# A change to a kernel

A Trainium2 kernel in raw Bass. Each change is traced through the code before it is run; then its result is given, and at the end why.

## The inputs

From the reference program:

~~~python
D_MODEL = 2048
BATCH = 1
SEQ = 256
DEPTH = 1
MEM_LEN = 256
MIX_W = D_MODEL
LRU_W = MIX_W // 4
LRU_BLOCKS = 4
LRU_CONV = 4
LRU_C = 8.0
ML_W = 3 * MIX_W // 8
ML_HEADS = 4
ML_DH = ML_W // ML_HEADS
ML_QKV_BLOCK = 4
ML_CONV = 4
ML_CHUNK = 128
MO_W = MIX_W - LRU_W - ML_W
MO_HEADS = 6
MO_DH = MO_W // MO_HEADS
MOBA_BLOCK = 256
MOBA_TOPK = 3
MOBA_Q_CHUNK = 16
XA_HEADS = 4
XA_DH = 128
XA_W = XA_HEADS * XA_DH
RMS_EPS = 1e-6
LN_EPS = 1e-5
NEG_INF = -1e30
SPLIT_SIZES = (LRU_W, LRU_W, ML_W, ML_W, ML_W, ML_HEADS, ML_HEADS, MO_W, MO_W, MO_W, MO_W)
IN_COLS = sum(SPLIT_SIZES)
SPLIT_POINTS = tuple(int(v) for v in np.cumsum(SPLIT_SIZES)[:-1])
DEPTH_2 = 2
GRID_W = 64
CTX_LEN = 256
N_MIXERS = 2
N_POOL_LAYERS = (DEPTH_2 + N_MIXERS - 1) // N_MIXERS
N_MLA_LAYERS = DEPTH_2 // N_MIXERS
POOL_WIDTH = D_MODEL
POOL_GROUPS = 4
POOL_GROUP_DIM = POOL_WIDTH // POOL_GROUPS
POOL_WINDOWS = (2, 4, 8, 16)
MLA_HEADS = 16
Q_LORA_RANK = 512
KV_LORA_RANK = 512
Q_BLOCK = 128
def setup_inputs(seed=0):
    out = dict(first_inputs(seed))
    for name, value in second_inputs(seed + 1).items():
        if name != "x":
            out[name + "_2"] = value
    return out
def setup_inputs(seed=0):
    import zlib
    import numpy as np
    out = dict(_drawn_inputs(seed))
    spreads = {}
    factors = {'mix_norm_g': 2.87,
     'lru_ba': 8.0,
     'lru_bx': 8.0,
     'ml_conv_b': 5.031,
     'ml_bi': 64.0,
     'ml_norm_g': 7.864,
     'xa_norm_g': 8.0,
     'mem_norm_g': 8.0,
     'ada_b_2': 3.274,
     'pool_b_grp_2': 8.0,
     'mla_q_norm_2': 3.429}
    for name, (base, spread) in spreads.items():
        noise = np.random.default_rng([zlib.crc32(name.encode()), seed]).standard_normal(out[name].shape)
        drawn = base * np.exp(spread * noise) if base else spread * noise
        out[name] = jnp.asarray(drawn.astype(out[name].dtype))
    for name, factor in factors.items():
        out[name] = (out[name] * factor).astype(out[name].dtype)
    return out
~~~

## The kernel

This version passes the check below. Parts that the changes do not touch are left out, as marked.

~~~python
from contextlib import ExitStack
import numpy as np
import concourse.bass as bass
from concourse import mybir
F32 = mybir.dt.float32
F32R = mybir.dt.float32r
ACT = mybir.ActivationFunctionType
ALU = mybir.AluOpType
AX = mybir.AxisListType
P = 128
T = 256
D = 2048
KD = D // P
GW = 512
KC = 4
# ... lines 16 to 18 left out
class Product:
    def __init__(self, name, w, chunks, groups, tiles, seqs, kind, k_groups=1, stride=GW, width=None, pack=None,
                 half=0, src="xs", dest=None, col0=0, korder=None, banks=8, first=None):
        self.name, self.w = name, w
        self.chunks = chunks
        self.groups = groups
        self.tiles = tiles
        self.seqs = seqs
        self.kind = kind
        self.stride = stride
        self.width = width or tiles * P
        self.pack = pack
        self.half = half
        self.src = src
        self.dest = dest
        self.col0 = col0
        self.korder = korder or list(range(chunks))
        self.banks = banks
        self.first = first
        self.primed = 0
        self.two_sums = kind == "sum1"
RINGS = {8: [0, 1, 2, 3, 5, 6, 7], 5: [0, 1, 2, 3, 7], 6: [0, 1, 2, 3, 6, 7], 4: [0, 1, 2, 3]}
def plan(steps):
    chunk = tile = turn = 0
    banks = 8
    count = {"dve": 0, "act": 0}
    last = {}
    for p in steps:
        p.chunk0, p.tile0 = chunk, tile
        p.freed = "act" if p.kind in ("copy1", "copy2", "grp", "gain1", "gain2") else "dve"
        p.free0 = count[p.freed]
# ... lines 50 to 52 left out
        if p.banks != banks:
            turn, banks = 0, p.banks
        if p.first is not None:
            turn = p.first
        for i in range(p.groups):
            for n in range(p.tiles):
                if p.banks == 2:
                    bank = 2 * (i % 2) + n // 2
                    count[p.freed] += 1
                    p.bank[i, n], p.bank_wait[i, n] = bank, None if n % 2 else last.get(bank)
# ... lines 63 to 68 left out
                p.bank[i, n], p.bank_wait[i, n] = bank, last.get(bank)
                last[bank] = (p.freed, count[p.freed])
    return chunk
VECTORS = [
# ... lines 73 to 87 left out
    of = {
        "mem_g": a["mem_norm_g"][0], "mix_g": a["mix_norm_g"][0], "c": a["c_2"][0], "c_ctx": a["c_ctx_2"],
        "lru_conv_w": a["lru_conv_w"][0], "xa_g": a["xa_norm_g"][0], "final_g": a["final_norm_g"],
        "pre0": a["pre_norm_2"][0], "ada_b0": a["ada_b_2"][0], "ada_b1": a["ada_b_2"][1], "pre1": a["pre_norm_2"][1],
        "post0": a["post_norm_2"][0], "post1": a["post_norm_2"][1], "pool_b": a["pool_b_grp_2"][0],
        "pool_s": a["pool_scale_2"][0], "ml_conv_w": a["ml_conv_w"][0], "ml_conv_b": a["ml_conv_b"][0],
# ... lines 94 to 103 left out
LX, LZ, U, O, Z, G = 40, 44, 48, 54, 60, 66
XAK, XAV = 32, 36
CT0 = 16
YT0 = 32
KT, KTOK = 67, 73
MIXED = [16 + n for n in range(16)] + [67, 68, 69, 70, 48, 49, 50, 51]
# ... lines 110 to 112 left out
class Steps:
    def __init__(self, sem, order):
        self.sem, self.order, self.done = sem, {key: n + 1 for n, key in enumerate(order)}, 0
        self.chain = None
    def inc(self, ins, *key):
        self.done += 1
        assert self.order[key] == self.done, (key, self.order[key], self.done)
        ins.then_inc(self.sem, 1)
        if self.chain:
            self.chain.wait_ge(self.sem, self.done)
    def wait(self, eng, *key):
        eng.wait_ge(self.sem, self.order[key])
def build(nc, a, out):
    w_in, w_out = a["w_in"][0], a["w_out"][0]
    wq, wkv, wo = a["xa_wq"][0], a["xa_wkv"][0], a["xa_wo"][0]
# ... lines 128 to 136 stand in the diff
    xo = Product("xo", wo, 1, 4, 4, 1, "add1", src="ps", dest=0, banks=6)
    pu = [Product(f"pu{g}", pw_in, 4, 1, 4, 2, "copy2", dest=("pool_u", g), col0=g * GW, banks=6) for g in range(4)]
    pg = [Product(f"pg{g}", a["pool_w_grp_2"][0][g], 1, 1, 4, 2, "grp", src="ps", dest=("y", 4 * g), banks=6) for g in range(4)]
    pgate = [Product(f"pgate{g}", pw_in, 4, 1, 4, 2, "gate2", dest=("y", 4 * g), col0=D + g * GW, banks=6) for g in range(4)]
    po = Product("po", pw_out, 4, 4, 4, 2, "gain2", src="mixed", dest=("y", 0), korder=[3, 2, 1, 0], banks=6)
    ckv = Product("ckv", mw_in, 4, 1, 4, 2, "copy2", dest=("y", 4), col0=GW, banks=6)
    kr = Product("kr", mw_in, 4, 1, 1, 2, "copy2", dest=("kr", 0), col0=2 * GW, width=64, pack="twice", banks=6)
# ... lines 144 to 150 left out
    uq = [Product(f"uq{j}", mw_uq, 1, 1, 3, 1, "copy1", half=1, width=384, pack="heads", col0=384 * j, dest=Q_SETS[j % 2], banks=4)
          for j in range(8)]
    ukv = [Product(f"ukv{j}", mw_ukv, 1, 1, 4, 2, "copy2", src="ps", col0=GW * j, dest=KV_SETS[j % 2], banks=4) for j in range(8)]
    mo = Product("mo", mw_out, 4, 4, 2, 1, "token", width=GW, banks=4)
    pool_chain = [pu[3], pu[2], pg[3], pu[1], pg[2], pu[0], pg[1], pgate[3], pg[0], pgate[2], pgate[1], pgate[0], po]
    products = [kv, win_a, win_b, win_c, mixa, mixo, xq, xo] + pool_chain + [cq, mg01, mg2, ckv, kr, mg3]
    for j in range(8):
# ... lines 158 to 168 stand in the diff
    STRIP0, STRIP1, FIRST_ROWS = 28, 76, 64
    SPARSE[po] = {(i, j): 2 if (i, j) < (3, 2) else 0 for i in range(4) for j in range(4)}
    UNITS, unit = {}, 0
    for p in products:
        for key in [(p.name, i, j) for i in range(p.groups) for j in range(p.chunks)]:
            n = SPARSE[p].get(key[1:], 0) if p in SPARSE else ada.get(p, 0)
            UNITS[key] = list(range(unit, unit + n))
# ... lines 176 to 179 left out
    ctx = ExitStack()
    with ctx:
        def sb(name, shape, dt=F32):
            return ctx.enter_context(nc.sbuf_tensor(name, shape, dt))
        def sem(name):
            return ctx.enter_context(nc.semaphore(name))
        all_steps = []
        def steps(name, order):
            st = Steps(sem(name), order)
            all_steps.append((name, st))
            return st
        BIG = sb("big", [P, NB, T])
# ... lines 192 to 204 left out
        PV = sb("vectors", [P, 3 * P])
        place = vector_places()
        V = {name: PV[:, place[name]:place[name] + n] for name, n in VECTORS}
        MODS = sb("modulations", [P, 6, KD])
        SC = sb("silu_c", [P, 2, KD])
        ident = sb("ident", [P, P])
        ones = sb("ones", [P, P])
        RST = sb("rstd", [P, T])
        small = sb("small", [P, 64])
        CQ_BIAS = sb("latent_query_bias", [P, 4])
        EPS = small[:, 60:61]
        EPSLN = small[:, 61:62]
        EPSSQ = small[:, 62:63]
        PB = [ctx.enter_context(nc.psum_tensor(f"bank{i}", [P, 512], F32)) for i in range(8)]
        raw_ready = [[sem(f"raw_ready{n}{h}") for h in range(2)] for n in range(2)]
        hi_ready, lo_ready, chunk_done, tile_done = sem("hi_ready"), sem("lo_ready"), sem("chunk_done"), sem("tile_done")
        dve_freed, act_freed = sem("bank_freed_dve"), sem("bank_freed_act")
        gate_ready, resid = sem("gate_ready"), sem("residual_step")
        ada_loaded = [sem("ada_loaded0"), sem("ada_loaded1")]
        ada_summed, rows_moved, rows_turned = sem("ada_summed"), sem("ada_rows_moved"), sem("ada_rows_turned")
        gate_rows_in = sem("gate_rows_in")
        ada_link = sem("ada_link")
        strips_done, strip_columns = sem("ada_strips_done"), sem("strip_columns")
# ... lines 228 to 234 stand in the diff
        def spare(n):
            return XSF[:, n // 2, n % 2, T:2 * T]
        SMALL = PSF[:, :, :, :].rearrange("p k a t -> p (k a t)")
        blockmask, mlmask = spare(19)[:, 0:P], spare(19)[:, P:2 * P]
        block = ctx.enter_context(nc.Block())
        def sp_chunk(sp, p, i, j):
            c = p.chunk0 + p.chunks * i + j
            slot = c % 2
            cols = slice(p.col0 + p.stride * i, p.col0 + p.stride * i + p.width)
            for h in range(2):
                if c >= 2:
                    sp.wait_ge(lo_ready, 2 * (c - 2) + h + 1)
                row = (p.korder[j] * KC + 2 * h) * P
                src = p.w[row:row + 2 * P, cols].rearrange("(k p) n -> p k n", p=P)
                sp.dma_start(RAW[:, slot, 2 * h:2 * h + 2, 0:p.width], src).then_inc(raw_ready[slot][h], 16)
# ... lines 250 to 256 left out
        def sp_unit(sp, u):
            part, us = u % 8, u % 2
            if u >= 2 and in_strips(u - 2):
                sp.wait_ge(strips_done, (u - 2 - STRIP0) // 2 + 1)
            elif u >= 2:
                sp.wait_ge(ada_link, links(u - 1))
            layer, m = divmod(u // 8, 12)
            src = a["ada_w_2"][layer, 2 * part * P:2 * (part + 1) * P, GW * m:GW * (m + 1)]
            sp.dma_start(ARAW[:, us], src.rearrange("(k p) n -> p k n", p=P)).then_inc(ada_loaded[us], 16)
# ... lines 266 to 279 left out
        def act_high(act, p, i, j):
            c = p.chunk0 + p.chunks * i + j
            slot = c % 2
            for h in range(2):
                act.wait_ge(raw_ready[slot][h], 16 * (c // 2 + 1))
                if c >= 2:
                    act.wait_ge(chunk_done, 2 * (c - 2) + h + 1)
                ks = slice(2 * h, 2 * h + 2)
                for view in packed(p):
                    ins = nc.scalar.activation(view(HI[:, slot, ks, :], False), view(RAW[:, slot, ks, :], True), ACT.Copy)
                ins.then_inc(hi_ready, 1)
        def dve_low(dve, p, i, j):
            c = p.chunk0 + p.chunks * i + j
            slot = c % 2
            for h in range(2):
                dve.wait_ge(hi_ready, 2 * c + h + 1)
                ks = slice(2 * h, 2 * h + 2)
                for view in packed(p):
                    ins = nc.vector.tensor_sub(view(LO[:, slot, ks, :], False), view(RAW[:, slot, ks, :], True),
                                               view(HI[:, slot, ks, :], False).bitcast(F32))
                ins.then_inc(lo_ready, 1)
# ... lines 301 to 305 left out
        def dest_ap(p, i, n):
# ... lines 307 to 310 left out
            if isinstance(p.dest, tuple):
                where, t0 = p.dest
# ... lines 313 to 325 left out
        def act_evac(act, p, i, only=None):
            for n in range(p.tiles) if only is None else [only]:
                if p.kind == "copy1":
                    wait_tile(act, p, i, n)
                    nc.scalar.activation(dest_ap(p, i, n), PB[p.bank[i, n]][:, 0:T], ACT.Copy).then_inc(act_freed, 1)
                elif p.kind == "copy2":
# ... lines 332 to 334 left out
                    if p.dest[0] == "pool_u":
                        if p.dest[1] < 3:
                            act.wait_ge(split_lo, splits[f"pp{p.dest[1] + 1}"] + n + 1)
                        src = src.rearrange("p (s t) -> p s t", s=2)
                        d = d[:, :, 8:8 + T]
                    nc.scalar.activation(d, src, ACT.Copy).then_inc(act_freed, 1)
                elif p.kind == "grp":
# ... lines 342 to 345 left out
                    nc.scalar.activation(dest_ap(p, i, n), PB[p.bank[i, n]][:, :], ACT.Identity,
                                         bias=PBS[:, k:k + 1], scale=V["pool_s"][:, k:k + 1]).then_inc(act_freed, 1)
                elif p.kind == "gain2":
# ... lines 349 to 352 left out
                    for q in range(2):
                        nc.scalar.activation(d[:, q * T:(q + 1) * T], bank[:, q * T:(q + 1) * T], ACT.Copy,
                                             scale=MODS[:, 4 + q, k:k + 1])
                    if k >= 3:
                        po_dve.wait(act, "s", k - 2)
                    nc.scalar.activation(ACC2 if k == 0 else SQ2[k % 2], bank[:, :], ACT.Square).then_inc(act_freed, 1)
# ... lines 359 to 368 left out
        def dve_evac(dve, p, i, only=None):
            for n in range(p.tiles) if only is None else [only]:
                d = dest_ap(p, i, n)
                if p.kind == "sum1":
                    wait_tile(dve, p, i, n)
                    both = PB[p.bank[i, n]][:, :].rearrange("p (s t) -> p t s", s=2)
                    nc.vector.tensor_reduce(d, both, AX.X, ALU.add).then_inc(dve_freed, 1)
                if p.kind == "gate1":
                    dve.wait_ge(gate_ready, p.gate0 + p.tiles * i + n + 1)
                    nc.vector.tensor_tensor(d, d, PB[p.bank[i, n]][:, 0:T], ALU.mult).then_inc(dve_freed, 1)
                elif p.kind == "add1":
                    wait_tile(dve, p, i, n | 1 if p.banks == 2 else n)
                    nc.vector.tensor_tensor(d, own_half(p, PB[p.bank[i, n]], n), d, ALU.add).then_inc(dve_freed, 1)
                elif p.kind == "root1":
                    wait_tile(dve, p, i, n)
                    nc.vector.tensor_tensor(d, PB[p.bank[i, n]][:, 0:T], RM if p is kv else RST[:, :], ALU.mult).then_inc(dve_freed, 1)
                elif p.kind == "latent1":
                    wait_tile(dve, p, i, n)
                    bank = PB[p.bank[i, n]]
                    nc.vector.tensor_copy(CQ_BIAS[:, n:n + 1], bank[:, T:T + 1])
                    nc.vector.tensor_tensor(d, bank[:, 0:T], RX, ALU.mult).then_inc(dve_freed, 1)
                elif p.kind == "gate2":
                    dve.wait_ge(gate_ready, p.gate0 + n + 1)
                    nc.vector.tensor_tensor(GT(p, n), GT(p, n), PB[p.bank[i, n]][:, :], ALU.mult).then_inc(dve_freed, 1)
                    dve.wait_ge(dve_freed, p.free0 + n + 1)
                    nc.vector.tensor_tensor(d, GT(p, n), d, ALU.mult).then_inc(resid, 1)
        def dve_unit(dve, u):
# ... lines 396 to 402 left out
            for k in range(2):
                for v in range(sides):
                    if (part == 0 or u == STRIP1) and k == 0:
                        ins = nc.vector.tensor_scalar(ACC[:, v], ARAW[:, us, k], SC[:, v, 2 * part:2 * part + 1], None, ALU.mult)
                    else:
                        dve.wait_ge(ada_link, links(u) + sides * k + v + 1 - sides)
                        ins = nc.vector.scalar_tensor_tensor(ACC[:, v], ARAW[:, us, k],
                                                             SC[:, v, 2 * part + k:2 * part + k + 1], ACC[:, v],
                                                             ALU.mult, ALU.add)
                    ins.then_inc(ada_link, 1)
        def dve_ada(dve, p, i, j):
            for u in UNITS[p.name, i, j]:
                if not in_strips(u):
                    dve_unit(dve, u)
        ZC = ACC[:, :, :].rearrange("p a t -> p (a t)")[:, 0:16 * 43].rearrange("p (k c) -> p k c", c=43)
        def dve_strip_columns(dve):
            dve.wait_ge(ada_summed, sums_before(STRIP0 // 8 + 1))
            nc.vector.memset(ZC, 0.0).then_inc(strip_columns, 1)
            dve.wait_ge(strip_columns, 1)
            for v in range(2):
                nc.vector.tensor_copy(ZC[:, :, 11 + 12 * v:12 + 12 * v], SC[:, v, :].unsqueeze(2)).then_inc(strip_columns, 1)
            nc.vector.tensor_tensor(SUM4[:, :], ident[:, 0:24], ident[:, 32:56], ALU.add).then_inc(strip_columns, 1)
            for n in range(2):
                dve.wait_ge(strip_columns, 4 + n)
                nc.vector.tensor_tensor(SUM4[:, :], SUM4[:, :], ident[:, 64 + 32 * n:88 + 32 * n], ALU.add).then_inc(strip_columns, 1)
# ... lines 428 to 460 left out
        def act_rows(act, turn):
# ... lines 462 to 465 left out
            nc.scalar.activation(ROWS[turn][0:rows_, :], PB[4][0:rows_, :], ACT.Copy).then_inc(rows_moved, 1)
# ... lines 467 to 471 left out
        def pool_gate_rows(pool):
            pool.wait_ge(chunk_done, 2 * (mg3.chunk0 + mg3.chunks))
            for q in range(4):
                bias = a["ada_b_2"][1:2, 2 * D + GW * q:2 * D + GW * (q + 1)]
                gain = a["post_norm_2"][1:2, GW * q:GW * (q + 1)]
                pool.dma_start(GATE_BIAS[q], halves(bias).to_broadcast([P, 2, T])).then_inc(gate_rows_in, 16)
                pool.dma_start(GATE_GAIN[q], halves(gain).to_broadcast([P, 2, T])).then_inc(gate_rows_in, 16)
# ... lines 479 to 495 left out
        def pe_block(pe, p, i, j, n, k):
# ... lines 497 to 500 left out
            first, last = j == 0 and k == 0, j == p.chunks - 1 and k == KC - 1
# ... lines 502 to 519 left out
        def pe_chunk(pe, p, i, j, slab=None):
            c = p.chunk0 + p.chunks * i + j
            for h in range(2):
                pe.wait_ge(lo_ready, 2 * c + h + 1)
                for n in range(p.tiles):
                    if j == 0 and h == 0:
                        pe_bank(pe, p, i, n)
                    for k in (2 * h, 2 * h + 1):
                        ins = pe_block(pe, p, i, j, n, k)
                    if n == p.tiles - 1:
                        ins.then_inc(chunk_done, 1)
                    elif h == 1 and j == p.chunks - 1:
                        ins.then_inc(tile_done, 1)
            if slab is not None:
                pe_modulation(pe, slab)
# ... lines 535 to 576 left out
        def slab_after(p, i, j):
            done = [u for u in UNITS[p.name, i, j] if (u % 2 == 0 if in_strips(u) else u % 8 == 7 or u == STRIP0 - 1)]
            return done[0] if done else None
# ... lines 580 to 600 left out
        def act_product(act, p, former=None, last=True):
            for i in range(p.groups):
                for j in range(p.chunks):
                    if unprimed(p, i, j):
                        act_high(act, p, i, j)
                    if j == 0 and i:
                        act_evac(act, p, i - 1)
                    elif j == 0 and former:
                        act_evac(act, former, former.groups - 1)
            if last:
                act_evac(act, p, p.groups - 1)
        def dve_product(dve, p, former=None):
            for i in range(p.groups):
                for j in range(p.chunks):
                    if unprimed(p, i, j):
                        dve_low(dve, p, i, j)
                    if former and i == 0 and j == 0:
                        dve_evac(dve, former, former.groups - 1)
                    if p is win_a and i and j == 0:
                        dve_evac(dve, win_a, i - 1)
                    dve_ada(dve, p, i, j)
        def pe_product(pe, p, ready=None):
            for i in range(p.groups):
                for j in range(p.chunks):
                    if i == 0 and ready:
                        ready(pe, j)
# ... lines 627 to 636 stand in the diff
            act.wait_ge(loaded[h], 16)
            return nc.scalar.activation(rows[:, h], rows[:, h], ACT.Square, accum_out=sums[:, h:h + 1])
        def row_diagonal(diag, sums, h):
            return nc.vector.tensor_scalar(diag[:, h * P:(h + 1) * P], ident[:, :], sums[:, h:h + 1], None, ALU.mult)
        def src_tiles(n, k, count=1):
            t0, st = n["src"]
# ... lines 643 to 647 left out
        def act_norm_high(act, n, first=0, last=None):
            for k in range(first, n["nk"] if last is None else last):
                act.wait_ge(hf_ready, n["hf0"] + k + 1)
                if n["shift"] is None:
                    nc.scalar.activation(n["dst"](k, 0), hf_tile(n, k), ACT.Copy).then_inc(xh_ready, 1)
                else:
                    nc.scalar.activation(n["dst"](k, 0), hf_tile(n, k), ACT.Identity, bias=n["shift"](k)).then_inc(xh_ready, 1)
        def dve_operand(dve, n, first, last):
            def low(k):
                dve.wait_ge(xh_ready, n["xh0"] + k + 1)
                hf, hi, lo = hf_tile(n, k), n["dst"](k, 0).bitcast(F32), n["dst"](k, 1)
                if n["shift"] is None:
                    nc.vector.tensor_sub(lo, hf, hi).then_inc(xs_ready, 1)
                else:
                    nc.vector.scalar_tensor_tensor(lo, hf, n["shift"](k), hi, ALU.add, ALU.subtract).then_inc(xs_ready, 1)
# ... lines 663 to 665 left out
                nc.vector.scalar_tensor_tensor(hf_tile(n, k), src_tiles(n, k), n["gain"](k), n["rst"],
                                               ALU.mult, ALU.mult).then_inc(hf_ready, 1)
# ... lines 668 to 694 left out
        sc_act = sem("silu_c_sigmoid")
        def dve_setup(dve):
            setup.inc(nc.vector.memset(ones[:, :], 1.0), "ones")
            setup.inc(nc.vector.memset(EPS, RMS_EPS), "eps")
            setup.inc(nc.vector.memset(EPSLN, LN_EPS), "epsln")
            setup.inc(nc.vector.memset(EPSSQ, RMS_EPS * RMS_EPS), "epssq")
            setup.inc(nc.vector.memset(PICK[:, :], 0.0), "pick0")
            setup.wait(dve, "pick0")
            setup.inc(nc.vector.memset(PICK[:, 31:32], 1.0), "pick1")
# ... lines 704 to 716 stand in the diff
            setup.wait(pe, "ones")
            for i in range(2):
                for j in range(4):
                    if i == 0:
                        front_dve.wait(pe, "lm", j)
                    pe_chunk(pe, kv, i, j, slab_after(kv, i, j))
                    if (i, j) == (0, 2):
                        front_dve.wait(pe, "am", 3)
# ... lines 725 to 734 stand in the diff
            act.dma_start(PV[:, :], a["vectors"]).then_inc(vec_in, 16)
            act.dma_start(ident[:, :], a["ident"]).then_inc(ident_in, 16)
            act.wait_ge(vec_in, 16)
            for v, name in enumerate(("c", "c_ctx")):
# ... lines 739 to 795 stand in the diff
                act.dma_start(spare(16 + n)[0:4, :], a["sel"][:, n * T:(n + 1) * T]).then_inc(sel_in, 16)
            act.dma_start(blockmask, a["blockmask"]).then_inc(blocks_in, 16)
            act.dma_start(mlmask, a["mlmask"]).then_inc(mask_in, 16)
            for n, w in enumerate(("ml_wq", "ml_wk", "ml_wv")):
                act.dma_start(MW[:, n], a[w][0].rearrange("(t g) i o -> (g i) t o", g=32)).then_inc(mw_in, 16)
            act_product(act, win_b, last=False)
# ... lines 802 to 824 stand in the diff
            dve_low(dve, kv, 0, 1)
# ... lines 826 to 835 stand in the diff
            assert place["c"] == CCOL and place["c_ctx"] == CCOL + 16
            setup.wait(dve, "silu")
            dve_low(dve, kv, 0, 2)
# ... lines 839 to 868 stand in the diff
            dve_evac(dve, win_b, 0)
# ... lines 870 to 878 stand in the diff
            sp_chunk(sp, kv, 0, 1)
# ... lines 880 to 896 stand in the diff
        stages = {"pe": 0, "act": 0, "dve": 0}
        def stage_end(eng, me):
            stages[me] += 1
            eng.drain().then_inc(ends[me], 1)
# ... lines 901 to 905 left out
        def dve_log1p(dve, st, y, t, z, z2, out_):
# ... lines 907 to 916 left out
            last = "h17"
            for c in (15, 13, 11, 9, 7, 5, 3):
                st.wait(dve, last)
                last = f"h{c}"
                st.inc(v.scalar_tensor_tensor(t, t, 1.0 / c, z2, ALU.add, ALU.mult), last)
            st.wait(dve, last)
# ... lines 923 to 926 left out
        mw_in = sem("ml_w_in")
# ... lines 928 to 931 left out
        gb_in = sem("gate_bias_in")
# ... lines 933 to 952 left out
        def act_lru_tap(act, b):
            lru_tap.inc(nc.scalar.activation(xc(b), tile(LX + b), ACT.Identity, bias=V["lru_conv_b"][:, b:b + 1],
                                             scale=V["lru_conv_w"][:, 12 + b:13 + b]), "c3", b)
# ... lines 956 to 961 left out
            lru_dve.inc(v.scalar_tensor_tensor(sp4, spz, 2.0, spt, ALU.mult, ALU.add), "sp")
# ... lines 963 to 1009 left out
        split_hi, split_lo = sem("split_high"), sem("split_low")
# ... lines 1011 to 1016 left out
        def act_split(act, name, k, src, dst):
            nc.scalar.activation(dst, src, ACT.Copy).then_inc(split_hi, 1)
# ... lines 1019 to 1032 left out
        fg_in, sel_in, lw_in = sem("forget_rows_in"), sem("sel_in"), sem("lru_w_in")
# ... lines 1034 to 1038 left out
        def act_rates(act):
            s = nc.scalar.activation
            mg_dve.wait(act, "bm")
            mg_act.inc(s(rows(25).rearrange("p (c l) -> p c l", c=2), rB.rearrange("p (c l) -> p c l", c=2), ACT.Exp,
                         scale=-1.0), "em")
# ... lines 1044 to 1132 left out
        def act_ml_tap(act, i):
            ml_tap.inc(nc.scalar.activation(UCT(i), tile(U + i), ACT.Identity, bias=V["ml_conv_b"][:, i:i + 1],
                                            scale=V["ml_conv_w"][:, 18 + i:19 + i]), "c3", i)
# ... lines 1136 to 1186 left out
        units = [(h, c) for h in range(4) for c in range(2)]
# ... lines 1188 to 1477 left out
        def pe_middle(pe):
# ... lines 1479 to 1483 left out
            for c in range(8):
                i, j = divmod(c, 2)
                pe_chunk(pe, mixa, i, j, slab_after(mixa, i, j))
                pe_moba(pe, c)
        def act_middle(act):
            for c in range(24):
                i, j = divmod(c, 4)
                if c == 0:
# ... lines 1492 to 1504 stand in the diff
        def dve_middle(dve):
            for c in range(24):
                i, j = divmod(c, 4)
                if c == 0:
# ... lines 1509 to 1519 stand in the diff
            dve_moba(dve, 8)
            dve_evac(dve, mixa, 3)
        def slopes(n):
# ... lines 1523 to 1526 left out
        dist_in = sem("distances_in")
# ... lines 1528 to 1537 left out
        exp_table = sem("exp_table")
# ... lines 1539 to 1556 left out
        def pe_cross(pe):
# ... lines 1558 to 1574 left out
            for h in range(HEADS):
                pe.wait_ge(dve_freed, xq.free0 + h + 1)
# ... lines 1577 to 1586 left out
        def act_cross(act):
# ... lines 1588 to 1601 left out
            def high(h):
                cr_pe.wait(act, "o", h)
                act_split(act, "xo", h, cr_out(h)[:, 0:T], cr_operand(h, 0))
            s(small[:, 63:64], EPS, ACT.Exp).then_inc(exp_table, 1)
# ... lines 1606 to 1618 left out
        def dve_cross(dve):
# ... lines 1620 to 1631 left out
            def low(h):
                dve_split(dve, "xo", h, cr_out(h)[:, 0:T], cr_operand(h, 1), cr_operand(h, 0))
# ... lines 1634 to 1660 left out
        def pe_moba(pe, c):
# ... lines 1662 to 1686 left out
            def output(h):
# ... lines 1688 to 1690 left out
                else:
                    mb_act.wait(pe, "v", 2)
                for kt in range(2):
                    ins = pe.matmul(PB[7][:, 0:T], tile(MV[h])[:, kt * P:(kt + 1) * P], MP(h)[:, kt, :],
# ... lines 1695 to 1701 stand in the diff
                scores(0)
            elif c == 1:
                turn_values(2)
                scores(1)
# ... lines 1706 to 1715 left out
        def act_moba(act, c):
# ... lines 1717 to 1721 left out
            def exponentials(h):
# ... lines 1723 to 1725 left out
                for qt in range(2):
                    mb_act.inc(s(ML(h)[:, qt, :], ML(h)[:, qt, :], ACT.Exp, bias=mb_stat(h)[:, qt:qt + 1], scale=scale_o,
                                 accum_out=mb_stat(h)[:, 2 + qt:3 + qt]), "e", h, qt)
            def probs(h):
                mb_pe.wait(act, "t", h)
                if h >= 2:
# ... lines 1732 to 1737 stand in the diff
                values(0)
                values(1)
                exponentials(0)
            elif c == 2:
# ... lines 1742 to 1798 left out
        def dve_mods(dve, l, turn):
# ... lines 1800 to 1802 left out
            for w in range(2):
                v.tensor_tensor(four_cols(MODS[:, 2 + w, :]), turned(turn)[:, w, 0:4, :], four_cols(V[f"ada_b{l}"][:, 0:16]), ALU.add).then_inc(md, 1)
                v.tensor_tensor(four_cols(MODS[:, w, :]), turned(turn)[:, w, 4:8, :], four_cols(V[f"ada_b{l}"][:, 16:32]), ALU.add).then_inc(md, 1)
                mdc[0] += 2
                dve.wait_ge(md, mdc[0])
                v.scalar_tensor_tensor(MODS[:, w, :], MODS[:, w, :], 1.0, V[f"pre{l}"], ALU.add, ALU.mult).then_inc(md, 1)
                mdc[0] += 1
        GFS = MODS[:, 4, :]
        def dve_final_gains(dve):
            v = nc.vector
            dve.wait_ge(md, mdc[0])
            v.tensor_tensor(MODS[:, 0, :], MODS[:, 0, :], V["final_g"], ALU.mult).then_inc(md, 1)
            v.tensor_tensor(GFS, V["final_g"], V["final_g"], ALU.mult).then_inc(md, 1)
            mdc[0] += 2
        def dve_gates(dve, l, turn):
# ... lines 1818 to 1820 left out
            for w in range(2):
                v.tensor_tensor(four_cols(MODS[:, 4 + w, :]), turned(turn)[:, w, 8:12, :], four_cols(V[f"ada_b{l}"][:, 32:48]), ALU.add).then_inc(md, 1)
                mdc[0] += 1
                dve.wait_ge(md, mdc[0])
                v.tensor_tensor(MODS[:, 4 + w, :], MODS[:, 4 + w, :], V[f"post{l}"], ALU.mult).then_inc(md, 1)
# ... lines 1826 to 1859 left out
        def act_mixo(act):
            s = nc.scalar.activation
            def operand(i):
                for n in range(4):
                    k = 4 * i + n
                    act.wait_ge(dve_freed, mixo.free0 + k + 1)
# ... lines 1866 to 1872 left out
            for q in range(4):
                act.dma_start(four_of(CT0, q), a["ctx_t"][:, 4 * q:4 * q + 4, :]).then_inc(ctx_in[q], 16)
# ... lines 1875 to 1902 left out
        def dve_mixo(dve):
# ... lines 1904 to 1942 left out
            ctx_dve.wait(dve, "rx")
# ... lines 1944 to 1970 left out
        def act_xo(act):
            def squares(i):
                for n in range(4):
                    k = 4 * i + n
                    act.wait_ge(dve_freed, xo.free0 + k + 1)
                    if n == 0 and i:
                        xo_pe.wait(act, "s", i - 1)
                    xo_act.inc(nc.scalar.activation(SQM[n], tile(k), ACT.Square, scale=GFS[:, k:k + 1]), "s", k)
# ... lines 1979 to 2017 left out
        PBS = small[:, 0:16]
        edges_in = sem("edge_factors_in")
        def GT(p, n):
            t0 = 32 if p is pgate[3] else 64
# ... lines 2022 to 2030 left out
        def dve_pool(dve, g, n):
# ... lines 2032 to 2049 left out
            last = "el"
            if g:
# ... lines 2052 to 2054 left out
                last = "er"
# ... lines 2056 to 2071 left out
        def act_gated(act, q):
            last = pg[0] if q == 3 else pgate[0]
# ... lines 2074 to 2080 left out
        def act_pools(act):
            former = None
            for p in pool_chain[:-1]:
# ... lines 2084 to 2109 left out
                former = p
# ... lines 2111 to 2123 left out
        def dve_pools(dve):
            former = None
            for p in pool_chain[:-1]:
# ... lines 2127 to 2172 left out
                former = p
# ... lines 2174 to 2282 left out
                po_dve.inc(nc.vector.tensor_tensor(ACC2[:, 0:T], ACC2[:, 0:T], tile(72 + n), ALU.add), "sx", n)
# ... lines 2284 to 2314 left out
        four = lambda r: r.unsqueeze(1).to_broadcast([P, 4, T])
# ... lines 2316 to 2409 left out
        def dve_latents(dve):
# ... lines 2411 to 2429 left out
            def squares(q):
                post_act.wait(dve, "c", q)
                st.inc(v.tensor_tensor(SQC[0], SQC[0], SQC[q], ALU.add), "ca", q)
# ... lines 2433 to 2582 left out
        before = lambda j, u, n: divmod(4 * j + u - n, 4)
# ... lines 2584 to 3022 left out
~~~

## The check

Each version is built for the chip and then run in the instruction-level simulator with its race detector on. The run must end, and the outputs must be finite and agree with the reference within bounds. A version can fail by a data race, a semaphore race, a deadlock, NaN or inf, wrong values, a read of memory that it has not written, or a refusal by the build. The simulator fills memory that was never written with NaN and refuses most reads of bytes that still belong to an earlier tile. The race detector takes semaphore waits and drains, with what follows from them, as order. Queue order serves between TensorE's matmuls and transposes, except in the row-tile case below; on another engine it does not order a compute instruction's write after an earlier compute instruction's read, whatever the distance. It also counts as data races, when nothing orders them, two engines on one PSUM bank and 32-partition quadrant, reads included; two matmuls from different row tiles of one tiling mode into one bank and quadrant; and two Pool instructions in which different Q7 cores both read or both write the same 16 partitions, the cores being counted from each operand's start partition. A wait on an engine's compute instruction covers its earlier compute instructions. Most reads of SBUF or PSUM bytes last written under another tensor's name are refused, padding included.

## Change 1, to the kernel above

~~~diff
--- before.py
+++ after.py
@@ -128,9 +128,9 @@
     pw_in, pw_out = a["pool_w_in_2"][0], a["pool_w_out_2"][0]
     mw_in, mw_out, mw_uq, mw_ukv = a["mla_w_in_2"][0], a["mla_w_out_2"][0], a["mla_w_uq_2"][0], a["mla_w_ukv_2"][0]
     kv = Product("kv", wkv, 4, 2, 4, 1, "root1", half=1, dest=XAK, banks=5)
-    win_a = Product("win_a", w_in, 4, 6, 4, 1, "sum1", dest=LX)
-    win_b = Product("win_b", w_in, 4, 1, 3, 1, "sum1", dest=LX + 24, col0=6 * GW)
-    win_c = Product("win_c", w_in, 4, 6, 4, 1, "copy1", dest=MIXED, col0=3336, banks=4)
+    win_a = Product("win_a", w_in, 4, 6, 4, 1, "root1", dest=LX)
+    win_b = Product("win_b", w_in, 4, 1, 3, 1, "root1", dest=LX + 24, col0=6 * GW)
+    win_c = Product("win_c", w_in, 4, 6, 4, 1, "root1", dest=MIXED, col0=3336, banks=4)
     mixa = Product("mixa", w_out, 2, 4, 4, 1, "add1", half=1, dest=0, korder=[0, 1], banks=2)
     mixo = Product("mixo", w_out, 2, 4, 4, 1, "add1", half=1, dest=0, korder=[2, 3], banks=2)
     xq = Product("xq", wq, 4, 1, 4, 1, "root1", dest=40, banks=5)
@@ -158,11 +158,10 @@
         products += [uq[j], ukv[j]]
     products += [mo]
     plan(products)
-    ada = {win_a: 1, po: 2}
+    ada = {win_a: 1, win_b: 1, po: 2}
     ada.update({p: 1 for p in pu})
     ada.update({p: 2 for p in pg + pgate + uq + ukv})
-    SPARSE = {kv: {(1, 0): 2, (1, 1): 2},
-              win_c: {divmod(c, 4): 2 for c in range(1, 24, 2)},
+    SPARSE = {win_c: {divmod(c, 4): 2 for c in range(1, 24, 2)},
               mixa: {(i, 1): 2 for i in range(4)},
               mixo: {(i, 1): 2 for i in range(4)},
               xq: {(0, 1): 2, (0, 3): 2}, xo: {(1, 0): 2, (3, 0): 2}}
@@ -228,7 +227,7 @@
         freed = {"dve": dve_freed, "act": act_freed}
         ident_in, blocks_in, mask_in, vec_in = [sem(n + "_in") for n in ("ident", "blockmask", "mlmask", "vectors")]
         mem_in, x_in, ctx_in = [[sem(f"{n}_in{q}") for q in range(4)] for n in ("mem", "x", "ctx")]
-        x_rows_in, ctx_rows_in = [[sem(f"{n}_rows_in{h}") for h in range(2)] for n in ("x", "ctx")]
+        ctx_rows_in = [sem(f"ctx_rows_in{h}") for h in range(2)]
         hf_ready, xh_ready, xs_ready = sem("normed"), sem("operand_high"), sem("operand_ready")
         out_done, md = sem("out_done"), sem("modulation_step")
         tile = lambda t: BIG[:, t, :]
@@ -627,10 +626,10 @@
                     pe_chunk(pe, p, i, j, slab_after(p, i, j))
         def tok(t0):
             return BIG[:, t0:t0 + 16, :].rearrange("p (a k) t -> p a (k t)", a=2)
-        X_ROWS, CTX_ROWS = tok(48), tok(48)
+        CTX_ROWS = tok(48)
         RM = tile(76)
-        DIAG_X, DIAG_CTX = tile(77), tile(48)
-        XSUM, CTXSUM = small[:, 18:20], small[:, 58:60]
+        DIAG_CTX = tile(48)
+        CTXSUM = small[:, 58:60]
         def load_rows(eng, rows, src, h, loaded):
             eng.dma_start(rows[:, h], src[h * P:(h + 1) * P, :]).then_inc(loaded[h], 16)
         def row_squares(act, rows, h, sums, loaded):
@@ -704,13 +703,10 @@
         front_pe = steps("front_pe", [("rm",), ("rx",)])
         root_table = sem("root_table")
         front_act = steps("front_act_steps", [("hm", 0), ("hm", 1), ("sm", 0), ("hm", 2), ("sm", 1), ("hm", 3), ("sm", 2),
-                          ("sm", 3), ("rm",), ("sx", 0), ("sx", 1), ("rx",), ("gx", 0), ("gx", 1), ("hx", 0), ("hx", 1),
-                          ("gx", 2), ("gx", 3), ("hx", 2), ("hx", 3)])
+                          ("sm", 3), ("rm",)] + [("hx", q) for q in range(4)] + [("sx", q) for q in range(4)] + [("rx",)])
         front_dve = steps("front_dve_steps", [("lm", 0), ("lm", 1), ("lm", 2), ("lm", 3), ("am", 1), ("am", 2), ("am", 3),
-                          ("rm",), ("rx",), ("dx", 0), ("dx", 1), ("bx",), ("nx", 0), ("nx", 1),
-                          ("lx", 0), ("lx", 1), ("nx", 2), ("lx", 2), ("nx", 3), ("lx", 3)])
+                          ("rm",)] + [("lx", q) for q in range(4)] + [("ax", q) for q in range(1, 4)] + [("rx",)])
         SQF = [BIG[:, 64:68, :], BIG[:, 68:72, :], BIG[:, 40:44, :], BIG[:, 44:48, :]]
-        HFX = [BIG[:, 72:76, :], BIG[:, 68:72, :]]
         four_of = lambda t0, q: BIG[:, t0 + 4 * q:t0 + 4 * q + 4, :]
         operand_of = lambda half, q, part: XS[:, 4 * q:4 * q + 4, part, half * T:(half + 1) * T]
         def pe_front(pe):
@@ -725,10 +721,18 @@
                         for k in range(4):
                             ins = pe.matmul(PB[5][:, 0:T], ones[:, :], SQF[0][:, k, :], start=k == 0, stop=k == 3)
                         front_pe.inc(ins, "rm")
+            for i in range(6):
+                for j in range(4):
+                    if i == 0:
+                        front_dve.wait(pe, "lx", j)
                     if (i, j) == (1, 0):
-                        front_dve.wait(pe, "dx", 1)
-                        front_pe.inc(pe.matmul(PB[6][:, 0:T], ones[:, :], DIAG_X, start=True, stop=True), "rx")
-            pe_product(pe, win_a, lambda e, j: front_dve.wait(e, "lx", j))
+                        front_act.wait(pe, "rx")
+                    pe_chunk(pe, win_a, i, j, slab_after(win_a, i, j))
+                    if (i, j) == (0, 2):
+                        front_dve.wait(pe, "ax", 3)
+                        for k in range(4):
+                            ins = pe.matmul(PB[6][:, 0:T], ones[:, :], SQF[0][:, k, :], start=k == 0, stop=k == 3)
+                        front_pe.inc(ins, "rx")
             pe_product(pe, win_b)
         def act_front(act):
             s = nc.scalar.activation
@@ -739,57 +743,43 @@
                 s(SC[:, v, :], V[name], ACT.Sigmoid).then_inc(sc_act, 1)
             setup.wait(act, "eps")
             s(small[:, 63:64], EPS, ACT.Sqrt).then_inc(root_table, 1)
-            def memory_high(q):
-                act.wait_ge(mem_in[q], 16)
+            def channels_high(half, t0, gain, q, loaded, name):
+                act.wait_ge(loaded[q], 16)
                 for k in range(4):
-                    ins = s(operand_of(1, q, 0)[:, k, :], tile(CT0 + 4 * q + k), ACT.Copy,
-                            scale=V["mem_g"][:, 4 * q + k:4 * q + k + 1])
-                front_act.inc(ins, "hm", q)
-            def memory_squares(q):
-                front_act.inc(s(SQF[q], four_of(CT0, q), ACT.Square), "sm", q)
+                    ins = s(operand_of(half, q, 0)[:, k, :], tile(t0 + 4 * q + k), ACT.Copy,
+                            scale=V[gain][:, 4 * q + k:4 * q + k + 1])
+                front_act.inc(ins, name, q)
+            def squares(t0, q, name):
+                front_act.inc(s(SQF[q], four_of(t0, q), ACT.Square), name, q)
+            memory_high = lambda q: channels_high(1, CT0, "mem_g", q, mem_in, "hm")
+            x_high = lambda q: channels_high(0, 0, "mix_g", q, x_in, "hx")
             memory_high(0)
             act_high(act, kv, 0, 0)
             memory_high(1)
             act_high(act, kv, 0, 1)
-            memory_squares(0)
+            squares(CT0, 0, "sm")
             memory_high(2)
-            memory_squares(1)
+            squares(CT0, 1, "sm")
             memory_high(3)
-            memory_squares(2)
-            memory_squares(3)
+            squares(CT0, 2, "sm")
+            squares(CT0, 3, "sm")
             act_high(act, kv, 0, 2)
             act_high(act, kv, 0, 3)
             front_pe.wait(act, "rm")
             front_act.inc(s(RM, PB[5][:, 0:T], ACT.Sqrt, bias=EPS, scale=1.0 / D), "rm")
-            for h in range(2):
-                front_act.inc(row_squares(act, X_ROWS, h, XSUM, x_rows_in), "sx", h)
-            front_act.wait(act, "sx", 1)
-            front_act.inc(s(XSUM, XSUM, ACT.Sqrt, bias=EPS, scale=1.0 / D), "rx")
-            def gained(q):
-                act.wait_ge(x_in[q], 16)
-                if q == 1:
-                    front_dve.wait(act, "am", 3)
-                if q >= 2:
-                    front_dve.wait(act, "lx", q - 2)
-                for k in range(4):
-                    ins = s(HFX[q % 2][:, k, :], tile(4 * q + k), ACT.Copy, scale=V["mix_g"][:, 4 * q + k:4 * q + k + 1])
-                front_act.inc(ins, "gx", q)
-            def high(q):
-                front_dve.wait(act, "nx", q)
-                front_act.inc(s(operand_of(0, q, 0), HFX[q % 2], ACT.Copy), "hx", q)
-            gained(0)
-            gained(1)
-            act_high(act, kv, 1, 0)
-            high(0)
-            high(1)
-            act_high(act, kv, 1, 1)
-            gained(2)
-            gained(3)
-            act_high(act, kv, 1, 2)
-            high(2)
-            high(3)
-            act_high(act, kv, 1, 3)
-            act_product(act, win_a, last=False)
+            for j in range(4):
+                act_high(act, kv, 1, j)
+                x_high(j)
+            for j in range(4):
+                act_high(act, win_a, 0, j)
+                if j == 0:
+                    for q in range(4):
+                        squares(0, q, "sx")
+            front_pe.wait(act, "rx")
+            front_act.inc(s(RST[:, :], PB[6][:, 0:T], ACT.Sqrt, bias=EPS, scale=1.0 / D), "rx")
+            for i in range(1, 6):
+                for j in range(4):
+                    act_high(act, win_a, i, j)
             act.dma_start(LW[:, 0:4], a["lru_wa"][0].rearrange("g i o -> i g o")).then_inc(lw_in, 16)
             act.dma_start(LW[:, 4:8], a["lru_wx"][0].rearrange("g i o -> i g o")).then_inc(lw_in, 16)
             for n in range(2):
@@ -802,23 +792,22 @@
             act_high(act, win_c, 0, 0)
         def dve_front(dve):
             v, st = nc.vector, front_dve
-            four = RST[:, :].unsqueeze(1).to_broadcast([P, 4, T])
             dve_setup(dve)
             dve.wait_ge(vec_in, 16)
-            def memory_low(q):
-                front_act.wait(dve, "hm", q)
+            def channels_low(half, t0, gain, q, high, name):
+                front_act.wait(dve, high, q)
                 for k in range(4):
-                    ins = v.scalar_tensor_tensor(operand_of(1, q, 1)[:, k, :], tile(CT0 + 4 * q + k),
-                                                 V["mem_g"][:, 4 * q + k:4 * q + k + 1],
-                                                 operand_of(1, q, 0)[:, k, :].bitcast(F32), ALU.mult, ALU.subtract)
-                st.inc(ins, "lm", q)
-            def normed(q):
-                front_act.wait(dve, "gx", q)
-                st.wait(dve, "bx")
-                st.inc(v.tensor_tensor(HFX[q % 2], HFX[q % 2], four, ALU.mult), "nx", q)
-            def low(q):
-                front_act.wait(dve, "hx", q)
-                st.inc(v.tensor_sub(operand_of(0, q, 1), HFX[q % 2], operand_of(0, q, 0).bitcast(F32)), "lx", q)
+                    ins = v.scalar_tensor_tensor(operand_of(half, q, 1)[:, k, :], tile(t0 + 4 * q + k),
+                                                 V[gain][:, 4 * q + k:4 * q + k + 1],
+                                                 operand_of(half, q, 0)[:, k, :].bitcast(F32), ALU.mult, ALU.subtract)
+                st.inc(ins, name, q)
+            def add_squares(squared, name, q):
+                front_act.wait(dve, squared, q)
+                if q > 1:
+                    st.wait(dve, name, q - 1)
+                st.inc(v.tensor_tensor(SQF[0], SQF[0], SQF[q], ALU.add), name, q)
+            memory_low = lambda q: channels_low(1, CT0, "mem_g", q, "hm", "lm")
+            x_low = lambda q: channels_low(0, 0, "mix_g", q, "hx", "lx")
             memory_low(0)
             dve_low(dve, kv, 0, 0)
             memory_low(1)
@@ -826,10 +815,7 @@
             memory_low(2)
             memory_low(3)
             for q in range(1, 4):
-                front_act.wait(dve, "sm", q)
-                if q > 1:
-                    st.wait(dve, "am", q - 1)
-                st.inc(v.tensor_tensor(SQF[0], SQF[0], SQF[q], ALU.add), "am", q)
+                add_squares("sm", "am", q)
             dve.wait_ge(sc_act, 2)
             setup.inc(v.tensor_tensor(SC[:, :, :], SC[:, :, :], PV[:, CCOL:CCOL + 32].rearrange("p (v k) -> p v k", v=2),
                                       ALU.mult), "silu")
@@ -839,30 +825,31 @@
             dve_low(dve, kv, 0, 3)
             front_act.wait(dve, "rm")
             st.inc(v.reciprocal(RM, RM), "rm")
+            st.wait(dve, "rm")
+            for j in range(4):
+                dve_low(dve, kv, 1, j)
+                if j == 0:
+                    dve_evac(dve, kv, 0)
+                x_low(j)
+            for j in range(4):
+                dve_low(dve, win_a, 0, j)
+                if j == 0:
+                    dve_evac(dve, kv, 1)
+                elif j == 1:
+                    add_squares("sx", "ax", 1)
+                    add_squares("sx", "ax", 2)
+                elif j == 2:
+                    add_squares("sx", "ax", 3)
+                dve_ada(dve, win_a, 0, j)
             front_act.wait(dve, "rx")
-            st.inc(v.reciprocal(XSUM, XSUM), "rx")
+            st.inc(v.reciprocal(RST[:, :], RST[:, :]), "rx")
             st.wait(dve, "rx")
-            dve.wait_ge(ident_in, 16)
-            for h in range(2):
-                st.inc(row_diagonal(DIAG_X, XSUM, h), "dx", h)
-            dve_low(dve, kv, 1, 0)
-            dve_evac(dve, kv, 0)
-            front_pe.wait(dve, "rx")
-            st.inc(v.tensor_copy(RST[:, :], PB[6][:, 0:T]), "bx")
-            normed(0)
-            normed(1)
-            low(0)
-            dve_ada(dve, kv, 1, 0)
-            dve_low(dve, kv, 1, 1)
-            low(1)
-            dve_ada(dve, kv, 1, 1)
-            dve_low(dve, kv, 1, 2)
-            normed(2)
-            low(2)
-            normed(3)
-            low(3)
-            dve_low(dve, kv, 1, 3)
-            dve_product(dve, win_a, former=kv)
+            for i in range(1, 6):
+                for j in range(4):
+                    dve_low(dve, win_a, i, j)
+                    if j == 0:
+                        dve_evac(dve, win_a, i - 1)
+                    dve_ada(dve, win_a, i, j)
             dve_product(dve, win_b, former=win_a)
             dve_strip_columns(dve)
             dve_low(dve, win_c, 0, 0)
@@ -870,9 +857,6 @@
         def sp_front(sp):
             def load(t0, src, q, loaded):
                 sp.dma_start(four_of(t0, q), src[:, 4 * q:4 * q + 4, :]).then_inc(loaded[q], 16)
-            def units(i, j):
-                for u in UNITS[kv.name, i, j]:
-                    sp_unit(sp, u)
             load(CT0, a["mem_t"], 0, mem_in)
             sp_chunk(sp, kv, 0, 0)
             load(CT0, a["mem_t"], 1, mem_in)
@@ -880,17 +864,10 @@
             load(CT0, a["mem_t"], 2, mem_in)
             load(CT0, a["mem_t"], 3, mem_in)
             sp_chunk(sp, kv, 0, 2)
-            load_rows(sp, X_ROWS, a["x"][0], 0, x_rows_in)
             sp_chunk(sp, kv, 0, 3)
-            load_rows(sp, X_ROWS, a["x"][0], 1, x_rows_in)
-            load(0, a["x_t"], 0, x_in)
-            sp_chunk(sp, kv, 1, 0)
-            units(1, 0)
-            for q in range(1, 4):
+            for q in range(4):
                 load(0, a["x_t"], q, x_in)
-            for j in range(1, 4):
-                sp_chunk(sp, kv, 1, j)
-                units(1, j)
+                sp_chunk(sp, kv, 1, q)
             sp_product(sp, win_a)
             sp_product(sp, win_b)
         ends = {"pe": sem("stage_end_pe"), "act": sem("stage_end_act"), "dve": sem("stage_end_dve")}
@@ -1492,13 +1469,9 @@
                     act_high(act, win_c, 0, 1)
                 elif c not in (1, 2, 19):
                     act_high(act, win_c, i, j)
-                if j == 0 and i:
-                    act_evac(act, win_c, i - 1)
                 act_beside(act, c)
             for c in range(8):
                 act_high(act, mixa, *divmod(c, 2))
-                if c == 0:
-                    act_evac(act, win_c, 5)
                 act_moba(act, c)
             act_high(act, mixo, 0, 0)
             act_moba(act, 8)
@@ -1509,11 +1482,15 @@
                     dve_low(dve, win_c, 0, 1)
                 elif c not in (1, 19):
                     dve_low(dve, win_c, i, j)
+                if j == 0 and i:
+                    dve_evac(dve, win_c, i - 1)
                 dve_beside(dve, c)
                 dve_ada(dve, win_c, i, j)
             for c in range(8):
                 i, j = divmod(c, 2)
                 dve_low(dve, mixa, i, j)
+                if c == 0:
+                    dve_evac(dve, win_c, 5)
                 dve_moba(dve, c)
                 dve_ada(dve, mixa, i, j)
             dve_low(dve, mixo, 0, 0)
@@ -1695,7 +1672,7 @@
                                     start=kt == 0, stop=kt == 1)
                 mb_pe.inc(ins, "o", h)
             if c == 0:
-                pe.wait_ge(act_freed, win_c.free0 + 24)
+                pe.wait_ge(dve_freed, win_c.free0 + 24)
                 mf_dve.wait(pe, "y", 5)
                 turn_values(0)
                 turn_values(1)
@@ -1732,6 +1709,7 @@
                     mb_pe.wait(act, "o", h - 2)
                 mb_act.inc(s(MP(h).rearrange("p a t -> p (a t)"), PB[6][:, :], ACT.Copy), "pt", h)
             if c == 0:
+                act.wait_ge(dve_freed, win_c.free0 + 24)
                 for h in range(6):
                     mb_z.inc(s(tile(O + h), tile(MZ[h]), ACT.Sigmoid), "z", h)
             elif c == 1:
~~~

### Trace

1. The diff, in order.
- Kinds: win_a and win_b go from sum1 to root1, and win_c from copy1 to root1. `p.freed` of win_c becomes dve.
- Units: `ada` gains win_b: 1, and SPARSE loses kv.
- Semaphore `x_rows_in` goes. X_ROWS, DIAG_X (tile 77), XSUM and HFX go.
- The key lists of `front_act` and `front_dve` are rewritten.
- pe_front: the ones-matmul into PB[6] now reads SQF[0], after win_a (0,2).
- act_front: x_high writes XS half 0, four squares go to SQF, and the root goes to RST.
- dve_front: x_low, add_squares, the reciprocal of RST. The `ident_in` wait, diagonals and bank copy go.
- sp_front: x rows and kv units go, and x_t loads go beside kv (1,q).
- Middle: the win_c evacuation moves from ACT to DVE.
- pe_moba and act_moba wait on `dve_freed`.

2. Step lists. ACT increments rm, then hx 0..3 (after each `act_high(act, kv, 1, j)`), sx 0..3, rx: this matches the list. DVE increments rm, lx 0..3, ax 1, ax 2 (win_a j=1), ax 3 (j=2), rx: this matches as well. The assertion in `inc` holds.

3. Does the sum of squares deadlock? PE stops after win_a (0,2) for ax 3. DVE reaches ax 3 after dve_low (0,2), which needs act_high (0,2), which needs the chunk_done of (0,0), already issued. sx 0..3 come after act_high (0,0). ACT does act_high (0,3), needing chunk (0,1), and only then waits for front_pe rx. DVE does low (0,3) before it waits for ACT's rx. PE waits for ACT's rx at (1,0), and ACT needs nothing later from PE. No cycle.

4. Banks. kv has ring [0,1,2,3,7]: its eight tiles take 0,1,2,3,7,0,1,2. win_a restarts with turn 0: group 0 takes 0,1,2,3 and group 1 takes 5,6,7,0. PB[6] holds the sum and is read by ACT for RST. PE's write of bank 6 in group 1 follows `front_act.wait(pe, "rx")`. ACT's earlier read of PB[5] is covered by the same wait.

5. SQF reuse. SQF[0] is 64:68, SQF[1] 68:72, SQF[2] 40:44, SQF[3] 44:48. ACT rewrites them after `front_pe.wait(act, "rm")`. PE's rm followed am 3, so the DVE reads are covered. SQF[0] at ax 1 was written by sx 0, before sx 1, which DVE waits for. The win_a evacuation of group 0 writes 40..43 only after `st.wait(dve, "rx")`, which covers the DVE reads of SQF[2]. win_b writes 64..66 after PE's read, by way of rx.

6. x operand. ACT waits for x_in[q], writes XS half 0 part 0 and increments hx. DVE waits for hx and reads the same x tile, the high part and mix_g; vec_in was waited for. PE waits for lx j before chunk j. Mathematically (x·g)W times rstd equals the normed product. RST is written by ACT, inverted by DVE, and the own-engine wait precedes the first use.

7. Units. Before: kv 4 + win_a 24 = 28 = STRIP0. After: win_a 24 + win_b 4 = 28. Slabs end at u = 7, 15, 23 and 27; the last is in win_b (0,3), and pe_product passes slab_after. dve_strip_columns then waits for four sums. PE reaches u=27 with nothing pending from DVE beyond that unit. The count closes.

8. Middle evacuation. At c=4, dve_low (chunk 4) comes first, then the evacuation of group 0, whose PE tiles ended with chunk 3. PE chunk 4 needs bank 0 freed, and nothing in that evacuation needs chunk 4. In the last trip, mixa c=0, DVE does low, evacuation 5, then moba. PE and ACT wait for `win_c.free0 + 24` on dve_freed, and dve reaches it. ACT reads of overwritten tiles before act_high(c) are covered by hi_ready. Whether other left-out lines name act_freed for win_c, or reuse RST as scratch, is not printed.

9. Removed waits. The x_rows_in waits go with their buffers. `dve.wait_ge(ident_in, 16)` also goes, with row_diagonal. Does another DVE read of ident in the front depend on it? Yes: dve_strip_columns, called after win_b, has `tensor_tensor(SUM4[:, :], ident[:, 0:24], ident[:, 32:56], ALU.add)`, and two further adds read ident[:, 64:...] and ident[:, 96:...].

10. Who writes ident? `act.dma_start(ident[:, :], a["ident"]).then_inc(ident_in, 16)`, on the ACT queue. ACT then waits for vec_in only. The vectors load, which raises vec_in, is issued before the ident load, and the Trainium skill's DMA page says that completion is not FIFO per issuing engine; here neither vec_in nor a later ACT compute instruction proves that ident has landed.

11. Could another path carry it? dve_setup as printed waits for setup steps alone. dve_front, act_front and pe_front, fully visible in the after version, hold no ident_in wait. dve_strip_columns waits for ada_summed and strip_columns. ada_summed comes from PE's modulation sum; printed pieces point to PICK as its selector (`PICK[:, 31:32]` set to 1), and the sum into PB[4] has no evident need of ident. The body of pe_modulation and the first lines of dve_unit are left out, so an ident_in wait there cannot be excluded. On the printed lines, the removed wait was the only one before this read.

12. Effect. The DMA is issued at the start and SUM4 is built after win_b, so values would probably be right in time. But no semaphore orders the DMA write of ident before the DVE read, and between a DMA and a DVE instruction the detector takes only waits and drains, with what follows from them, as order. That would be reported as a data race in SBUF.

13. Weighing. The new norm, its banks, buffers and counts close. The win_c move closes on the printed lines, with unseen consumers as residual risk. The one fault found is the ident read by DVE without ident_in, met on every schedule unless a left-out line waits for it. The forecast is a data race.

Verdict before the run: it fails with a data race (chance of passing: 32 in 100).

### Result

The version failed with a data race.

~~~text
RaceCondition: Single-core race (core 0)
READ(ident) without proper synchronization with prior op WRITE(ident) that updates ident_in to 16, but this READ only waited on ident_in >= 0. The prior op is SDMA packets on HWDGE queue of Activation (qActDynamicHW) engines 0,1,2,3,4,5,6,7,8,9,10,11,12,13,14,15 (#1 on engine 0).
Prior Instruction I-1257 : ACT DMACopy out=[dt.float32@ident_set:[[128, 128], [1, 128]]] in=[dt.float32@in_ident_set:[[128, 128], [1, 128]]] queue=qActDynamicHW mode=Copy oob_is_err=True cce_op=AluOpType.bypass single_packet=False ant_dge_precooked=True  update:S[ident_in]+=16
Current Instruction I-4728 : DVE TensorTensor out=[dt.float32@strip_sum_set:[[24, 128], [1, 24]]] in=[dt.float32@ident_set:[[128, 128], [1, 24]], dt.float32@ident_set+32:[[128, 128], [1, 24]]] op=AluOpType.add  update:S[strip_columns]++1
~~~

## Trying a fix

Steps 9 to 12 found this fault: I-4728 is the DVE add into SUM4 that reads columns 0 to 24 and 32 to 56 of ident, and I-1257 is the ACT-queue load that raises ident_in to 16. The repair puts the removed wait back, ahead of that first add.

~~~diff
--- before.py
+++ after.py
@@ -421,4 +421,5 @@
             for v in range(2):
                 nc.vector.tensor_copy(ZC[:, :, 11 + 12 * v:12 + 12 * v], SC[:, v, :].unsqueeze(2)).then_inc(strip_columns, 1)
+            dve.wait_ge(ident_in, 16)
             nc.vector.tensor_tensor(SUM4[:, :], ident[:, 0:24], ident[:, 32:56], ALU.add).then_inc(strip_columns, 1)
             for n in range(2):
~~~

The load is issued at the start of the ACT stream and waits on nothing from DVE, so the new wait cannot deadlock. It orders this add and every later DVE read of ident. Two risks remain: a PE or ACT reader of ident that relied on the old DVE wait through a chain now broken, and a consumer of the moved win_c tiles in left-out lines. Later PE work likely follows DVE steps. Chance of passing: 66 in 100.

The patched version passed the check.

The run confirms that the full count of `ident_in` before the first add closes the race, and no second fault showed; the patched version was not run on a chip. The patch cures the fault and keeps the whole change. It gives up only the chance to start the three adds before the load has landed. The forecast's "Later PE work likely follows DVE steps" was a guess at left-out lines; the pass shows no unordered reader, not which steps order the others.

## Why change 1 failed

Before the change, `dve_front` ran `dve.wait_ge(ident_in, 16)` before `row_diagonal`. DVE executes that wait ahead of everything later in its stream, so it also protected `dve_strip_columns`.

The deciding rule is in the Trainium skill's DMA page: data has landed once the full increment of the DMA's own semaphore has arrived.

On a chip the hazard is real, since nothing guarantees that the data has landed. The load is issued at the start and the read comes after win_b, so stale data is improbable in practice; not run.

The trace in hindsight. The forecast was right. Steps 9 to 12 decided it, and they hold. Step 11 left open whether `pe_modulation` or the start of `dve_unit` supplied the order; the message settles that nothing did. Step 7's four sums rest on `sums_before`, whose body is not printed, though the slabs ending at units 7, 15, 23 and 27 agree with it. Step 4 rests partly on the left-out middle of `plan`. Step 8's doubt about unseen users of `act_freed` or RST for win_c is eased by the patched version, which passed with only this wait added.

To carry over. When a change deletes a block that held a wait on a DMA's semaphore, list every later access to that buffer, in other functions too, on the same engine and on any engine that relied on that wait through a chain of later waits. Find for each another path from the full increment.
